# A change to a kernel

A Trainium2 kernel in Tile for eight cores. Each change is traced through the code before it is run; then its result is given, and at the end why.

## The inputs

From the reference program:

~~~python
D_MODEL = 1024
BATCH = 1
SEQ = 2048
DEPTH = 1
MIX_WIDTH = D_MODEL
ATT_WIDTH = MIX_WIDTH // 2
RWKV_WIDTH = MIX_WIDTH - ATT_WIDTH
HD_ATT = 64
H_ATT = ATT_WIDTH // HD_ATT
HD_RWKV = 64
H_RWKV = RWKV_WIDTH // HD_RWKV
Q_LORA = 256
KV_LATENT = 128
IDX_HEADS = 8
IDX_DIM = 64
TOPK_MAX = 256
Q_BLOCK = 128
NUM_BUCKETS = 32
MAX_DISTANCE = 128
DECAY_LORA = 64
AAA_LORA = 64
GATE_LORA = 160
GN_EPS = 64e-5
ATT_COLS = Q_LORA + KV_LATENT + IDX_DIM + IDX_HEADS
RWKV_COLS = 3 * RWKV_WIDTH + DECAY_LORA + AAA_LORA + GATE_LORA
IN_COLS = ATT_COLS + RWKV_COLS
D_FF = -(-8 * D_MODEL // 768) * 256
NORM_EPS = 1e-6
kernel_name = "hybrid_dsa_rwkv7_sandwich_adaln"
~~~

The reference program's inputs, by name, type and shape, before any split over the cores:

~~~text
x: bfloat16 [1, 2048, 1024]
c: bfloat16 [1, 1024]
rel_bias: bfloat16 [32, 8]
ada_w: bfloat16 [1, 1024, 6144]
ada_b: bfloat16 [1, 6144]
mix_pre_norm: bfloat16 [1, 1024]
mix_post_norm: bfloat16 [1, 1024]
ffn_pre_norm: bfloat16 [1, 1024]
ffn_post_norm: bfloat16 [1, 1024]
w_in: bfloat16 [1, 1024, 2280]
q_norm: bfloat16 [1, 256]
w_uq: bfloat16 [1, 256, 8, 64]
w_idx_q: bfloat16 [1, 256, 8, 64]
kv_norm: bfloat16 [1, 128]
idx_k_norm: bfloat16 [1, 64]
w_uk: bfloat16 [1, 8, 128, 64]
w_uv: bfloat16 [1, 8, 128, 64]
mu_shift: bfloat16 [1, 1824]
w0: bfloat16 [1, 512]
w_decay_up: bfloat16 [1, 64, 512]
a0: bfloat16 [1, 512]
w_aaa_up: bfloat16 [1, 64, 512]
w_gate_up: bfloat16 [1, 160, 512]
k_k: bfloat16 [1, 512]
k_a: bfloat16 [1, 512]
r_k: bfloat16 [1, 8, 64]
ln_x_gain: bfloat16 [1, 512]
ln_x_bias: bfloat16 [1, 512]
w_out: bfloat16 [1, 1024, 1024]
w_ffn_gate: bfloat16 [1, 1024, 2816]
w_ffn_up: bfloat16 [1, 1024, 2816]
w_ffn_down: bfloat16 [1, 2816, 1024]
~~~

## The kernel

This version passes the check below. Parts that the changes do not touch are left out, as marked.

~~~python
import contextlib
import ml_dtypes
import numpy as np
import concourse.bass as bass
import concourse.tile as tile
from concourse import mybir
from concourse.libnrt import PhysicalAddress, get_dma_mask_from_physical, logical_to_physical_core_id
from concourse.kernels.custom_comms.mesh import tile_mesh_allgather_device, tile_mesh_alltoall_device
F32 = mybir.dt.float32
BF = mybir.dt.bfloat16
FH = mybir.dt.float16
FR = mybir.dt.float32r
AF = mybir.ActivationFunctionType
OP = mybir.AluOpType
AX = mybir.AxisListType
GROUPS = [list(range(8))]
ALL8 = ("core_a", "core_b", "hbm")
NBIS = 13
DFF = 2816
NFT = DFF // 128
def input_shard_spec():
    return {"ada_w": (None, None, ALL8), "ada_b": (None, ALL8)}
def _t5_bucket(rel):
    nf = np.maximum(rel, 1).astype(np.float32)
    large = 16 + (np.log(nf / np.float32(16)) / np.float32(np.log(8.0)) * np.float32(16)).astype(np.int32)
    return np.where(rel < 16, rel, np.minimum(large, 31))
def _consts():
    p = np.arange(128)
    hh, ii = p // 16, p % 16
    cols = {}
    cols["ident"] = np.eye(128)
    dup = np.zeros((128, 128))
    dup[p % 64, p] = 1
    cols["dup"] = dup
    cols["blk1"] = blk = (p[:, None] // 64 == p[None] // 64).astype(np.float64)
    cols["mlow"] = blk * (p[:, None] > p[None])
    cols["mup"] = blk * (p[:, None] < p[None])
    cols["mupi"] = blk * (p[:, None] <= p[None])
    D = np.zeros((128, 8, 128))
    for j in range(8):
        D[p, j, 16 * j + ii] = 1
    cols["D"] = D.reshape(128, 1024)
    cols["R"] = D.transpose(2, 1, 0).reshape(128, 1024)
    E = np.zeros((128, 16))
    E[p, p % 16] = 1
    cols["E"] = E
    F = np.zeros((128, 8))
    F[p, p // 16] = 1
    cols["F"] = F
    hs = np.zeros((128, 2))
    hs[p, p // 64] = 1
    cols["hsel"] = hs
    sel = np.zeros((128, 2, 64))
    for par in range(2):
        sel[64 * par + np.arange(64), par, np.arange(64)] = 1
    cols["sel"] = sel.reshape(128, 128)
    cols["ones"] = np.ones((128, 128))
    off, n = {}, 0
    for k, v in cols.items():
        off[k] = (n, v.shape[1])
        n += v.shape[1]
    arr = np.concatenate(list(cols.values()), 1).astype(np.float32)
    return arr, off
class Arena:
    def __init__(self, pool, base, size):
        self.pool, self.cur, self.end, self.tags = pool, base, base + size, {}
    def __call__(self, shape, dt, name, tag=None, bufs=1, size=0):
        tag = tag or name
        if tag not in self.tags:
            n = mybir.dt.size(dt)
            for d in shape[1:]:
                n *= d
            n = max(size, (n + 31) // 32 * 32)
            self.tags[tag] = self.cur, bufs
            self.cur += n * bufs
            assert self.cur <= self.end, (name, self.cur, self.end)
        off, bufs = self.tags[tag]
        return self.pool.tile(shape, dt, name=name, tag=tag, bufs=bufs, offset=off)
def kernel(tc, ins, outs):
    with contextlib.ExitStack() as es:
        _kernel(tc, ins, outs, es)
def _kernel(tc, ins, outs, es):
    nc = tc.nc
    pid = nc.sync.partition_id()
    V, S, G, PE = nc.vector, nc.scalar, nc.gpsimd, nc.tensor
    dma = nc.sync.dma_start
    def mm(out, lhsT, rhs, start, stop):
        PE.matmul(out, lhsT, rhs, start=start, stop=stop, skip_group_check=True)
    carr, coff = _consts()
    cdram = nc.inline_tensor(carr.astype(ml_dtypes.bfloat16), name="kconst_b")
    c32 = np.zeros((128, 54), np.float32)
    c32[:, :16] = np.arange(16)
    c32[:, 16:48] = 2.0 ** -np.arange(32)
    c32[:, 48:54] = [256.0, 1536.5, 1.0, -1.0, 0.0, 1.0]
    cdram32 = nc.inline_tensor(c32, name="kconst_f")
    rtab = np.zeros((8, 128, 2), np.float32)
    for r in range(8):
        rtab[r, :, 0] = r
        rtab[r, :, 1] = float(r > 0)
    rdram = nc.inline_tensor(rtab, name="kconst_r")
    v = np.arange(383)
    rel = 255 - v
    oh = np.zeros((32, 383), np.float32)
    oh[_t5_bucket(np.maximum(rel, 0)), v] = 1
    oh[31, :] -= 1
    ohdram = nc.inline_tensor(oh.astype(ml_dtypes.bfloat16), name="kconst_oh")
    big = es.enter_context(tc.sbuf_pool(name="big", bufs=1))
    pp = es.enter_context(tc.psum_pool(name="pp", bufs=1))
    KB = 1024
    cp = Arena(big, 0 * KB, 44 * KB)
    attw = Arena(big, 44 * KB, 28 * KB)
    qsE = Arena(big, 72 * KB, 12 * KB)
    qs = Arena(big, 84 * KB, 56 * KB)
    qsB = Arena(big, 178 * KB, 28 * KB)
    rkA = Arena(big, 72 * KB, 8 * KB)
    rkB = Arena(big, 80 * KB, 28 * KB)
    rkP = Arena(big, 80 * KB, 8 * KB)
    rkC = Arena(big, 92 * KB, 16 * KB)
    scA = Arena(big, 108 * KB, 32 * KB)
    early = Arena(big, 140 * KB, 38 * KB)
    ew = Arena(big, 178 * KB, 12 * KB)
    ixS = Arena(big, 116 * KB, 8 * KB)
    ixr = Arena(big, 124 * KB, 4 * KB)
    ck = Arena(big, 194 * KB, 12 * KB)
    cr = Arena(big, 140 * KB, 28 * KB)
    cs = Arena(big, 168 * KB, 30 * KB)
    cr1 = Arena(big, 168 * KB, 10 * KB)
    wk2 = Arena(big, 128 * KB, 12 * KB)
    fwA = Arena(big, 140 * KB, 25 * KB)
    fwX = Arena(big, 108 * KB, 16 * KB)
    fwW = Arena(big, 165 * KB, 40 * KB)
    fwD = Arena(big, 72 * KB, 55 * KB)
    fwO = Arena(big, 44 * KB, 28 * KB)
    fwP = Arena(big, 128 * KB, 12 * KB)
    PSB = {"ps": (0, 4), "wide": (0, 2), "acc": (8192, 1), "tp": (10240, 1), "r": (12288, 2), "acc2": (12288, 1), "tp2": (14336, 1)}
    def ps(tag="ps", dt=F32):
        off, bufs = PSB[tag]
        n = (512 if dt == F32 else 1024) * (2 if tag == "wide" else 1)
        return pp.tile([128, n], dt, name="ps_" + tag, tag=tag, bufs=bufs, offset=off)
    pos = {}
    def load_rows(part, dst, names, q):
        n = 0
        for name in names:
            src = ins[name]
            if len(src.shape) == 3:
                src = src.rearrange("o h d -> o (h d)")
            ln = src.shape[1]
            full, rem = ln // 128, ln % 128
            if full:
                q.dma_start(out=dst[n:n + full, :], in_=src[:, 0:full * 128].rearrange("o (a p) -> (o a) p", p=128))
            if rem:
                q.dma_start(out=dst[n + full:n + full + 1, 0:rem], in_=src[:, full * 128:ln])
            pos[name] = (part, n)
            n += full + (1 if rem else 0)
        return n
    crow = qs([14, 128], BF, "crow")
    load_rows(0, crow, ["c"], nc.sync)
    kb = cp([128, carr.shape[1]], BF, "kb")
    dma(out=kb[:, 0:256], in_=cdram[:, 0:256])
    nc.scalar.dma_start(out=crow[8:14, :], in_=ins["ada_b"].rearrange("o (a p) -> (o a) p", p=128))
    tabw = cp([1, 8], F32, "tabw")
    V.memset(tabw[:], 0.0)
    S.activation(tabw[:, 0:1], tabw[:, 1:2], AF.Exp)
    ada = qs([128, 8, 768], BF, "ada")
    adv = ins["ada_w"][0].rearrange("(k p) c -> p k c", p=128)
    for kt in range(0, 8, 2):
        dma(out=ada[:, kt:kt + 2, :], in_=adv[:, kt:kt + 2, :])
    vrow = [cp([128, 128], BF, f"vrow{i}") for i in range(2)]
    for i in range(2):
        G.memset(vrow[i][:], 0.0)
    load_rows(0, vrow[0], ["mix_pre_norm", "idx_k_norm", "kv_norm", "q_norm"], nc.sync)
    xc = qs([128, 2, 1024], BF, "xc")
    xi = cp([128, 2, 1024], BF, "xi")
    xcv = ins["x"].rearrange("o (r t p) d -> p (o r) t d", r=8, t=2)
    xiv = ins["x"].rearrange("o (t q r) d -> q t (o r) d", t=2, r=8)
    for t in range(2):
        dma(out=xc[:, t, :], in_=xcv[:, bass.ds(pid, 1), t, :].rearrange("q o d -> q (o d)"))
    watt = qs([128, 8, 456], BF, "watt")
    win = ins["w_in"][0].rearrange("(k p) c -> p k c", p=128)
    dma(out=watt[:, 0:4, 8:456], in_=win[:, 0:4, 0:448])
    kf = cp([128, c32.shape[1]], F32, "kf")
    rt = cp([128, 2], F32, "rt")
    xp = cp([8, 128], BF, "xp")
    wuq = qsE([128, 2, 512], BF, "wuq")
    wuk = qsE([128, 8, 64], BF, "wuk")
    rb = qsE([32, 8], BF, "rb")
    ohw = qsE([32, 376], BF, "ohw")
    rbw = qsE([32, 16 * 129], BF, "rbw")
    V.memset(rbw[:], 0.0)
    ones32 = qs([128, 128], F32, "ones32")
    V.memset(ones32[:], 1.0)
    wiq = qs([128, 2, 512], BF, "wiq")
    wrk = early([128, 8, 1824], BF, "wrk")
    wdu = early([128, 512], BF, "wdu")
    wgu = early([128, 2, 512], BF, "wgu")
    wuv = attw([128, 8, 64], BF, "wuv")
    def K(name):
        a, n = coff[name]
        return kb[:, a:a + n]
    identb = K("ident")
    id32 = cp([128, 128], F32, "id32")
    V.tensor_copy(id32[:], identb)
    ident32 = id32[:]
    ident16 = cp([128, 128], FH, "ident16")
    V.tensor_copy(ident16[:], identb)
    smask = cp([128, 1024], BF, "smask")
    G.memset(smask[:], 1.0)
    G.memset(smask[:].rearrange("p (c t) -> p c t", t=64)[:, :, 0], 0.0)
    nhalf = cp([128, 16], F32, "nhalf")
    G.memset(nhalf[:], -0.5)
    def rsqrt(out, in_):
        n = 1
        for d in in_.shape[1:]:
            n *= d
        G.tensor_tensor(out, in_, nhalf[:in_.shape[0], :n], op=OP.pow)
    def C(name, i=0, n=1):
        part, o = pos[name]
        return cv[:, 128 * part + o + i:128 * part + o + i + n]
    def row_stat(src, npart, ncol, inv_n, eps, out, tag):
        junk = cp([128, 1024], BF, "junk", bufs=1)
        S.activation(junk[:npart, :ncol], src, AF.Square, accum_out=out)
        V.tensor_scalar(out, out, inv_n, eps, op0=OP.mult, op1=OP.add)
        rsqrt(out, out)
    def rst(tag="rs", bufs=4):
        return cp([128, 1], F32, tag, bufs=bufs)
    def norm_x(xt, tag):
        rs = rst(tag, 1)
        row_stat(xt, 128, 1024, 1.0 / 1024, 1e-6, rs[:], tag)
        xn = qsB([128, 1024], F32, "xn" + tag)
        V.tensor_scalar(xn[:], xt, rs[:], None, op0=OP.mult)
        return xn
    pst = ps("ps", BF)
    PE.transpose(pst[:, :14], crow[:], identb[0:14, 0:14])
    ccol = cp([128, 14], F32, "ccol")
    V.tensor_copy(ccol[:], pst[:, :14])
    th = cp([128, 8], F32, "th")
    S.activation(th[:], ccol[:, 0:8], AF.Tanh, scale=0.5)
    sc32 = cp([128, 8], F32, "sc32")
    V.scalar_tensor_tensor(sc32[:], th[:], 1.0, ccol[:, 0:8], op0=OP.add, op1=OP.mult)
    V.tensor_scalar(sc32[:], sc32[:], 0.5, None, op0=OP.mult)
    schl = cp([128, 8, 2], FH, "schl")
    V.tensor_copy(schl[:, :, 0], sc32[:])
    V.tensor_tensor(schl[:, :, 1], sc32[:], schl[:, :, 0], op=OP.subtract)
    psm = ps()
    for kt in range(8):
        for j in range(6):
            mm(psm[:, 2 * j:2 * j + 2], ada[:, kt, 128 * j:128 * j + 128], schl[:, kt, :], kt == 0 and j == 0, kt == 7)
    mod_my = cp([128, 6], F32, "mod_my")
    V.tensor_reduce(mod_my[:], psm[:, 0:12].rearrange("p (j t) -> p j t", t=2), axis=AX.X, op=OP.add)
    V.tensor_tensor(mod_my[:], mod_my[:], ccol[:, 8:14], op=OP.add)
    V.tensor_copy(watt[0:1, 4:6, 8], mod_my[0:1, 0:2])
    dma(out=watt[:, 4:8, 8:456], in_=win[:, 4:8, 0:448])
    mod = cp([128, 8, 6], F32, "mod")
    tile_mesh_allgather_device(tc, mod[:], mod_my[:], "R p f -> S p R f", replica_groups=GROUPS)
    modv = mod[:].rearrange("p r j -> p (r j)")
    V.tensor_copy(xi[0:1, :, 0:4], mod[0:1, 0:2, 0:4])
    V.tensor_copy(xp[0:1, 0:4], mod[0:1, 0, 0:4])
    for t in range(2):
        dma(out=xi[:, t, :], in_=xiv[:, t, bass.ds(pid, 1), :].rearrange("q o d -> q (o d)"))
# ... lines 260 to 279 left out
    def load_cv(part):
        pst2 = ps("tp", BF)
        PE.transpose(pst2[:, :128], vrow[part][:], identb)
        V.tensor_copy(cv[:, 128 * part:128 * part + 128], pst2[:, :128])
        if part == 0:
            V.tensor_copy(cvb[:], pst2[:, :16])
# ... lines 286 to 319 left out
    pik = ps("tp")
# ... lines 321 to 349 left out
        p3 = ps("tp", FH)
# ... lines 351 to 473 left out
    def bcast_rows(col, nm):
        o = cp([128, 1024], BF, nm)
        for q in range(2):
            p = ps()
            for k in range(4):
                dg = cp([128, 128], FH, "dg", bufs=2)
                V.tensor_scalar(dg[:], identb, col[:, 4 * q + k:4 * q + k + 1], None, op0=OP.mult)
                mm(p[:, 128 * k:128 * k + 128], K("ones"), dg[:], True, True)
            S.copy(o[:, 512 * q:512 * q + 512], p[:])
        return o
    gmv = bcast_rows(g_m, "gmv")
    gfv = bcast_rows(g_f, "gfv")
    def proj(i, m):
        p = ps("r")
        for kt in range(8):
            mm(p[:m, 0:257], wrk[:, kt, 128 * i:128 * i + m], hc_hi[:, kt, :], kt == 0, kt == 7)
        return p
    omu = cp([128, 15], F32, "omu")
    V.tensor_scalar(omu[:], C("mu_shift", 0, 15), -1.0, 1.0, op0=OP.mult, op1=OP.add)
    def shifted(i, m, out):
        p = proj(i, m)
        s1 = ew([128, 257], F32, "s1", bufs=1)
        S.activation(s1[:m], p[:m, 0:257], AF.Copy, scale=C("mu_shift", i)[:m])
        V.scalar_tensor_tensor(out, p[:m, 1:257], omu[:m, i:i + 1], s1[:m, 0:256], op0=OP.mult, op1=OP.add)
# ... lines 498 to 512 left out
    GC = cp([128, 4, 4], F32, "GC")
# ... lines 514 to 519 left out
    CD = -0.5 * float(np.exp(-0.5))
# ... lines 521 to 525 left out
    L = rkB(A4, F32, "L")
# ... lines 527 to 561 left out
    G.tensor_tensor(f2(lp), f2(L), f2(ld), op=OP.subtract)
# ... lines 563 to 585 left out
    G.tensor_tensor(c4(Bh), c4(Btl), gcb, op=OP.mult)
    G.tensor_tensor(c4(Kh), c4(Kt), gcb, op=OP.mult)
    for a in range(4):
        V.tensor_scalar(rkk[:, a, :], r_[:, a, :], C("r_k", a), None, op0=OP.mult)
    G.tensor_tensor(f2(rkk), f2(rkk), f2(k2), op=OP.mult)
# ... lines 591 to 608 left out
    PQ = rkP([64, 4, 8, 128], BF, "PQ")
    DG = cr([128, 2, 8, 64], BF, "DG")
# ... lines 611 to 620 left out
    def v4(p):
        return p[:].rearrange("p (a n) -> p a n", a=4)
    P4 = [128, 4, 128]
    grp = {}
    def chunk_group(cpi, par):
# ... lines 626 to 630 left out
        def four(f):
            p = ps(ptag)
            for a in range(4):
                f(p[:, 128 * a:128 * a + 128], a)
            return p
        def masked(lh, rh, mask, dst, eng=V):
            p = four(lambda o, a: mm(o, sl(lh, a), sl(rh, a), True, True))
            if eng is G:
                S.copy(dst[:], v4(p))
                G.tensor_tensor(dst[:], dst[:], K(mask).unsqueeze(1).to_broadcast(P4), op=OP.mult)
            else:
                V.tensor_tensor(dst[:], v4(p), K(mask).unsqueeze(1).to_broadcast(P4), op=OP.mult)
            return dst
        gi = 2 * cpi + par
        NT = masked(Btl, At, "mup", cr(P4, BF, "NT0", bufs=2))
        N = cr(P4, BF, "N0", bufs=2)
# ... lines 647 to 651 left out
        X = crx(P4, BF, f"X{cpi}", bufs=4)
# ... lines 653 to 658 left out
        for k in range(6):
# ... lines 660 to 665 left out
            X = Xn
            if k < 5:
# ... lines 668 to 670 left out
                if k < 4:
# ... lines 672 to 674 left out
                    N = Nn
                NT = NTn
# ... lines 677 to 691 left out
                mm(p[0:64, 128 * a + 64:128 * a + 128], tk("K", a)[rows], tk("V", a)[rows], False, False)
                mm(p[0:64, 128 * a + 64:128 * a + 128], tk("B", a)[rows], X[rows, a, 64:128], False, True)
            S.copy(hsel(PQ), pv)
        FT = rkC([64, 4, 128], BF, f"FT{gi}")
        p = ps(ptag)
        for a in range(4):
            mm(p[0:64, 128 * a:128 * a + 128], X[:, a, 0:64], RbT[:, a, :], True, False)
            mm(p[0:64, 128 * a:128 * a + 128], K("sel")[:, 64 * par:64 * par + 64], Rt[:, a, 128 * cpi:128 * cpi + 128], False, True)
        S.copy(FT[:], p[0:64].rearrange("p (a n) -> p a n", a=4))
        grp[cpi, par] = (X, RbT, RkT, FT)
    def chunk_pair(cpi):
        gens = [chunk_group(cpi, par) for par in range(2)]
        while gens:
            for g in list(gens):
                if next(g, 1):
                    gens.remove(g)
    chunk_pair(0)
    Sj = ixS([128, 2, 8, 128], FR, "Sj")
    for t in range(2):
        sE = cp([128, 8, 16], BF, "sE", bufs=2)
        G.tensor_tensor(sE[:], K("E").unsqueeze(1).to_broadcast([128, 8, 16]), sgs[t][:].unsqueeze(2).to_broadcast([128, 8, 16]), op=OP.mult)
        p4 = ps("tp")
        mm(p4[:, 0:8], sE[:].rearrange("p h i -> p (h i)"), K("F"), True, True)
        sgc = cp([128, 8], F32, "sgc", bufs=2)
        V.tensor_copy(sgc[:], p4[:, 0:8])
        V.tensor_tensor(Sj[:, t], K("D").rearrange("p (j q) -> p j q", j=8), sgc[:].unsqueeze(2).to_broadcast([128, 8, 128]), op=OP.mult)
    scA.tags.update(pen=(108 * KB, 1), sc2=(116 * KB, 1), cjunk=(124 * KB, 1), score0=(128 * KB, 1), score1=(132 * KB, 1))
    pen = scA([128, 2, 1024], F32, "pen")
    itmp = scA([128, 1024], F32, "itmp", tag="score0")
    G.iota(itmp[:], pattern=[[1, 1024]], base=0, channel_multiplier=0, allow_small_or_imprecise_dtypes=True)
    itm2 = scA([128, 1024], F32, "itm2", tag="score1", size=8 * KB)
    G.iota(itm2[:], pattern=[[1, 1024]], base=0, channel_multiplier=-8, allow_small_or_imprecise_dtypes=True)
    V.tensor_scalar(pen[:, 0, :], itmp[:], -1e-30, None, op0=OP.mult)
    V.tensor_scalar(itmp[:], itmp[:], 1024.0, -1e-30, op0=OP.add, op1=OP.mult)
    V.tensor_scalar(itm2[:], itm2[:], rt[:, 0:1], -1e30, op0=OP.is_gt, op1=OP.mult)
    V.tensor_tensor(pen[:, 1, :], itmp[:], itm2[:], op=OP.add)
    def keyaps(base, k0, n):
        r = []
        k = k0
        while k < k0 + n:
            if k % 256 == 0 and k0 + n - k >= 256:
                m = (k0 + n - k) // 256
                r.append((k - k0, 256 * m, kvg[:, k // 256:k // 256 + m, base:base + 256]))
                k += 256 * m
            else:
                r.append((k - k0, 128, kvg[:, k // 256, base + k % 256:base + k % 256 + 128]))
                k += 128
        return r
    score = [scA([128, 1024 * (t + 1)], F32, f"score{t}") for t in range(2)]
    maskn = [attw([128, 1024 * (t + 1)], BF, f"maskn{t}") for t in range(2)]
    Bs = cp([128, 2], F32, "Bs")
    def idx_scores(t):
        bnd = cp([128, 4], F32, f"bnd{t}")
        nch = 2 * (t + 1)
        for c in range(nch):
            scps = ps("acc" if c % 2 == 0 else "tp")
            js = [j for j in range(7, -1, -1) if 128 * (8 * t + j + 1) > 512 * c]
            for j in js:
                n = min(512, 128 * (8 * t + j + 1) - 512 * c)
                p = ps()
                for o, w, ap in keyaps(512, 512 * c, n):
                    mm(p[:, o:o + w], iqT[:, t, j, :], ap, o == 0, False)
                for o, w, ap in keyaps(512, 512 * c, n):
                    mm(p[:, o:o + w], iqlo[:, t, j, :], ap[0:64], False, True)
                rhi = ixr([128, 512], FR, "rhi", bufs=2)
                S.activation(rhi[:, :n], p[:, :n], AF.Relu)
                mm(scps[:, :n], Sj[:, t, j, :], rhi[:, :n], j == js[0], j == js[-1])
            V.tensor_reduce(bnd[:, c:c + 1], scps[:], axis=AX.X, op=OP.max, apply_absolute_value=True)
            diag = c >= 2 * t
            pc = pen[:, 1 if diag else 0, 512 * (c % 2):512 * (c % 2) + 512]
            V.tensor_tensor(score[t][:, 512 * c:512 * c + 512], scps[:], pc, op=OP.add)
        B = Bs[:, t:t + 1]
        V.tensor_reduce(B, bnd[:, 0:nch], axis=AX.X, op=OP.max)
        V.tensor_scalar(B, B, 1.01, 1e-20, op0=OP.mult, op1=OP.add)
    idx_scores(0)
    bj0 = Arena(big, 204 * KB, 2 * KB)
    bs0 = Arena(big, 190 * KB, 4 * KB)
    def bisect(t):
        ZE, ZS = 1e-26, 2.0 ** -88
        nk = 1024 * (t + 1)
        na = 1024 * t
        nd = nk - na
        n1 = lambda nm: cp([128, 1], F32, f"{nm}{t}")
        tt_, cnt, sgn, u0, u1, z, sc, w, kth = [n1(nm) for nm in ("tt_", "cnt", "sgn", "u0", "u1", "z", "sc", "w", "kth")]
        B = Bs[:, t:t + 1]
        stp = cp([128, 32], F32, f"stp{t}")
        def junk():
            return scA([128, 2048], BF, "cjunk1", tag="cjunk") if t else bj0([128, 1024], BF, "cjunk0")
        def count():
            jk = junk()
            if t:
                jka = scA([128, 2048], BF, "cjunk2", tag="sc2")
                S.activation(jka[:, :na], score[t][:, nd:], AF.Sign, bias=tt_[:], scale=-1.0, accum_out=sgn[:])
            V.tensor_scalar(jk[:, :nd], score[t][:, :nd], tt_[:], 0.0, op0=OP.is_ge, op1=OP.add, accum_out=cnt[:])
            if t:
                V.scalar_tensor_tensor(cnt[:], cnt[:], 2.0, sgn[:], op0=OP.mult, op1=OP.subtract)
        lim = 512.0 - na if t else 256.0
        V.memset(tt_[:], ZE)
        count()
        V.tensor_scalar(u0[:], cnt[:], lim, None, op0=OP.is_ge)
        V.tensor_scalar(tt_[:], B, 0.5, ZE, op0=OP.mult, op1=OP.add)
        V.tensor_scalar(tt_[:], tt_[:], u0[:], -ZE, op0=OP.mult, op1=OP.add)
        count()
        V.tensor_scalar(u1[:], cnt[:], lim, None, op0=OP.is_ge)
        V.tensor_tensor(z[:], u1[:], u0[:], op=OP.is_gt)
        V.tensor_scalar(sc[:], z[:], -1.0, 1.0, op0=OP.mult, op1=OP.add)
        V.tensor_scalar(sc[:], sc[:], B, None, op0=OP.mult)
        V.scalar_tensor_tensor(sc[:], z[:], ZS, sc[:], op0=OP.mult, op1=OP.add)
        V.tensor_scalar(w[:], u1[:], 0.5, 0.75, op0=OP.mult, op1=OP.add)
        V.tensor_scalar(w[:], w[:], u0[:], -0.5, op0=OP.mult, op1=OP.add)
        V.tensor_tensor(tt_[:], w[:], sc[:], op=OP.mult)
        scl, inv, half = n1("scl"), n1("inv"), n1("half")
        V.tensor_scalar(inv[:], z[:], -1.0, 1.0, op0=OP.mult, op1=OP.add)
        V.tensor_scalar(inv[:], inv[:], B, None, op0=OP.mult)
        V.scalar_tensor_tensor(inv[:], z[:], 1e-30, inv[:], op0=OP.mult, op1=OP.add)
        V.reciprocal(scl[:], inv[:])
        V.tensor_tensor(tt_[:], tt_[:], scl[:], op=OP.mult)
        V.tensor_tensor(sc[:], sc[:], scl[:], op=OP.mult)
        a16 = scA([128, 2048], FH, "a16_1", tag="sc2") if t else bs0([128, 1024], FH, "a16_0", tag="sc2_0", size=4 * KB)
        lo6, hi6 = n1("lo6"), n1("hi6")
        V.tensor_scalar(lo6[:], inv[:], -60000.0, None, op0=OP.mult)
        V.tensor_scalar(hi6[:], inv[:], 60000.0, None, op0=OP.mult)
        V.tensor_scalar(score[t][:], score[t][:], lo6[:], hi6[:], op0=OP.max, op1=OP.min)
        V.tensor_scalar(a16[:, :nk], score[t][:], scl[:], None, op0=OP.mult)
        V.tensor_scalar(stp[:], kf[:, 16:48], sc[:], None, op0=OP.mult)
        for it in range(2, NBIS):
            jk = scA([128, 2048], FH, "cjunk1h", tag="cjunk") if t else bj0([128, 1024], FH, "cjunk0h", tag="cjunk0")
            V.tensor_scalar(jk[:, :nk], a16[:, :nk], tt_[:], 0.0, op0=OP.is_ge, op1=OP.add, accum_out=cnt[:])
            V.tensor_scalar(cnt[:], cnt[:], 256.0, -0.5, op0=OP.is_ge, op1=OP.add)
            V.scalar_tensor_tensor(tt_[:], cnt[:], stp[:, it - 1:it], tt_[:], op0=OP.mult, op1=OP.add)
        def finish():
            V.tensor_tensor(tt_[:], tt_[:], stp[:, NBIS - 1:NBIS], op=OP.add)
            V.scalar_tensor_tensor(half[:], tt_[:], -1.0, tt_[:], op0=OP.mult, op1=OP.max)
            V.tensor_scalar(half[:], half[:], 2.0 ** -10, 2.0 ** -23, op0=OP.mult, op1=OP.add)
            V.tensor_tensor(tt_[:], tt_[:], half[:], op=OP.add)
            V.tensor_tensor(tt_[:], tt_[:], inv[:], op=OP.mult)
            jk = junk()
            V.tensor_scalar(jk[:, :nk], score[t][:], tt_[:], 0.0, op0=OP.is_ge, op1=OP.add, accum_out=cnt[:])
            sc2 = scA([128, 2048], F32, "sc2_1", tag="sc2") if t else bs0([128, 1024], F32, "sc2_0", tag="sc2_0")
            V.scalar_tensor_tensor(sc2[:, :nk], jk[:, :nk], -1e32, score[t][:], op0=OP.mult, op1=OP.add)
            v8 = cp([128, 8], F32, f"v8_{t}")
            V.max(v8[:], sc2[:, :nk])
            V.tensor_scalar(cnt[:], cnt[:], -1.0, 255.0, op0=OP.mult, op1=OP.add)
            V.tensor_scalar(cnt[:], cnt[:], 0.0, 7.0, op0=OP.max, op1=OP.min)
            oh8 = cp([128, 8], F32, f"oh8_{t}")
            V.scalar_tensor_tensor(oh8[:], kf[:, 0:8], cnt[:], v8[:], op0=OP.is_equal, op1=OP.mult)
            V.tensor_reduce(kth[:], oh8[:], axis=AX.X, op=OP.add)
            if t == 0:
                V.tensor_scalar(kth[0:32, :], inv[0:32, :], -30000.0, None, op0=OP.mult)
            V.tensor_scalar(maskn[t][:], score[t][:], kth[:], -1e30, op0=OP.is_lt, op1=OP.mult)
        return finish
    bisect(0)()
    idx_scores(1)
    finish1 = bisect(1)
    chunk_pair(1)
    XB = cs([64, 8, 128], BF, "XB", bufs=2)
    G.memset(XB[:, :, 64:128], 0.0)
    G.tensor_copy(XB[:, :, 0:64], ident32[0:64, 0:64].unsqueeze(1).to_broadcast([64, 8, 64]))
    for c in range(4):
        XBn = cs([64, 8, 128], BF, "XB", bufs=2)
        for hf in range(2):
            p = ps("r")
            pv = p[0:64].rearrange("p (a n) -> p a n", a=4)
            mm(pv[:, :, 64:128], identb[0:64, 0:64], PQ[:, c, 4 * hf:4 * hf + 4, 64:128], True, False)
            for h in range(4 * hf, 4 * hf + 4):
                mm(p[0:64, 128 * (h - 4 * hf):128 * (h - 4 * hf) + 128], PQ[:, c, h, 0:64], XB[:, h, :], False, True)
            S.copy(XBn[:, 4 * hf:4 * hf + 4, :], pv)
        XB = XBn
    st_my = cs([64, 2, 8, 64], BF, "st_my")
    p = ps("r", BF)
    for h in range(8):
        PE.transpose(p[0:64, 64 * h:64 * h + 64], XB[:, h, 0:64], identb[0:64, 0:64])
    S.copy(st_my[:, 0].rearrange("p h n -> p (h n)"), p[0:64, 0:512])
    G.tensor_copy(st_my[:, 1], XB[:, :, 64:128])
    stg = cs([64, 8, 1024], BF, "stg")
    tile_mesh_allgather_device(tc, stg[:], st_my[:].rearrange("p a h n -> p (a h n)"), "R p f -> S p R f", replica_groups=GROUPS)
    Sall = cs([64, 8, 512], BF, "Sall")
    G.memset(Sall[:, 0, :], 0.0)
    G.tensor_copy(Sall[:, 1, :], stg[:, 0, 512:1024])
    for R in range(1, 7):
        p = ps("r")
        mm(p[0:64, :], identb[0:64, 0:64], stg[:, R, 512:1024], True, False)
        for h in range(8):
            mm(p[0:64, 64 * h:64 * h + 64], stg[:, R, 64 * h:64 * h + 64], Sall[:, R, 64 * h:64 * h + 64], False, True)
        S.copy(Sall[:, R + 1, :], p[0:64, :])
    Sc = rkB([64, 4, 512], BF, "Sc", tag="lp")
    V.tensor_copy(Sc[:, 0, :], Sall[:, bass.ds(V.partition_id(), 1), :].rearrange("p o n -> p (o n)"))
    for c in range(3):
        p = ps("r")
        mm(p[0:64, :], identb[0:64, 0:64], PQ[:, c, :, 64:128], True, False)
        for h in range(8):
            mm(p[0:64, 64 * h:64 * h + 64], PQ[:, c, h, 0:64], Sc[:, c, 64 * h:64 * h + 64], False, True)
        S.copy(Sc[:, c + 1, :], p[0:64, :])
    yr_my = cp([128, 8, 4, 32], BF, "yr_my")
    pys = []
    gn = Arena(big, 198 * KB, 6 * KB)
    for cpi in range(2):
        p = ps("r")
        for h in range(8):
            a, par = h // 2, h % 2
            X, RbT, RkT, FT = grp[cpi, par]
            mm(p[:, 64 * h:64 * h + 64], RkT[:, a, :], tokV[:, cpi, a, 64 * par:64 * par + 64], True, False)
            mm(p[:, 64 * h:64 * h + 64], RbT[:, a, :], X[:, a, 64:128], False, False)
            for e in range(2):
                mm(p[64 * e:64 * e + 64, 64 * h:64 * h + 64], FT[:, a, 64 * e:64 * e + 64], Sc[:, 2 * cpi + e, 64 * h:64 * h + 64], False, e == 1)
        pys.append(p)
    for cpi in range(2):
        p = pys[cpi]
        p8 = p[:].rearrange("p (h i) -> p h i", h=8)
        mean = cp([128, 8], F32, "gmean", bufs=2)
        V.tensor_reduce(mean[:], p8, axis=AX.X, op=OP.add, negate=True)
        V.tensor_scalar(mean[:], mean[:], 1.0 / 64, None, op0=OP.mult)
        yc = gn([128, 8, 64], F32, "yc1") if cpi else cs([128, 8, 64], F32, "yc", tag="stg")
        V.tensor_tensor(yc[:], p8, mean[:].unsqueeze(2).to_broadcast([128, 8, 64]), op=OP.add)
        sq = gn([128, 8, 64], F32, "sq1") if cpi else cs([128, 8, 64], F32, "sq", tag="Sall")
        S.activation(sq[:], yc[:], AF.Square)
        va = cp([128, 8], F32, "gva", bufs=2)
        V.tensor_reduce(va[:], sq[:], axis=AX.X, op=OP.add)
        V.tensor_scalar(va[:], va[:], 1.0 / 64, 64e-5, op0=OP.mult, op1=OP.add)
        rsqrt(va[:], va[:])
        yn = gn([128, 8, 64], FH, "yn1") if cpi else cs([128, 8, 64], FH, "yn", tag="XB")
        V.tensor_tensor(yn[:], yc[:], va[:].unsqueeze(2).to_broadcast([128, 8, 64]), op=OP.mult)
        pt = ps("r", FH)
        for a in range(4):
            PE.transpose(pt[:, 128 * a:128 * a + 128], yn[:, 2 * a:2 * a + 2, :].rearrange("p h i -> p (h i)"), ident16[:])
        y = gn([128, 4, 128], FH, "y1") if cpi else cs([128, 4, 128], FH, "y", tag="st_my")
        for a in range(4):
            S.activation(y[:, a, :], pt[:, 128 * a:128 * a + 128], AF.Identity, bias=C("ln_x_bias", a), scale=C("ln_x_gain", a))
        V.tensor_tensor(y[:], y[:], bv[:, :, 128 * cpi:128 * cpi + 128], op=OP.add)
        V.tensor_tensor(yr_my[:, :, :, 16 * cpi:16 * cpi + 16].rearrange("p s a m -> p a m s"), y[:].rearrange("p a (m s) -> p a m s", s=8), gT[:, :, 128 * cpi:128 * cpi + 128].rearrange("p a (m s) -> p a m s", s=8), op=OP.mult)
    yrT = cp([128, 8, 4, 32], BF, "yrT")
    tile_mesh_alltoall_device(tc, yrT[:].rearrange("p s a m -> p s (a m)"), yr_my[:].rearrange("p s a m -> p s (a m)"), replica_groups=GROUPS)
    yrc = attw([128, 4, 256], BF, "yrc")
    G.tensor_copy(yrc[:].rearrange("p a (s m) -> p a s m", s=8), yrT[:].rearrange("p s a m -> p a s m"))
    oT = attw([128, 8, 256], FH, "oT")
    yT = attw([128, 4, 256], BF, "yT")
    osbs = []
    JY = 4
    def attention(t, j):
        nb = 8 * t + j + 1
        n = 128 * nb
        nu = t + 1
        nms = cp([128, 2], F32, "nms", bufs=3)
        if t and j >= JY:
            G.tensor_copy(nms[0:1, :], yrc[0:1, 0, 0:2])
        sms = cp([128, 2], F32, "sms", bufs=3)
        sfx = ""
        ops = ps("acc" + sfx)
        for un in range(nu):
            k0 = 1024 * un
            nk = min(1024, n - k0)
            p = ps("wide")
            for c0 in range(0, nk, 512):
                w = min(512, nk - c0)
                for o, ww, ap in keyaps(0, k0 + c0, w):
                    mm(p[:, c0 + o:c0 + o + ww], qaT[:, t, j, :], ap, o == 0, False)
                b0 = max(n - 256, k0 + c0, 0)
                b1 = k0 + c0 + w
                if b1 > b0:
                    mm(p[:, b0 - k0:b1 - k0], ident16[:], Bt[:, b0 - (n - 256):b1 - (n - 256)], False, False)
                mm(p[:, c0:c0 + w], K("R")[:, 128 * j:128 * j + 128], maskn[t][:, k0 + c0:k0 + c0 + w], False, True)
            V.tensor_reduce(nms[:, un:un + 1], p[:, 0:nk], axis=AX.X, op=OP.max, negate=True)
            pr = wk2([128, 1024], FH, "pr", bufs=3)
            S.activation(pr[:, 0:nk], p[:, 0:nk], AF.Exp, bias=nms[:, un:un + 1], accum_out=sms[:, un:un + 1])
            pt = ps("tp" + sfx, FH)
            for b in range(nk // 128):
                PE.transpose(pt[:, 128 * b:128 * b + 128], pr[:, 128 * b:128 * b + 128], ident16[:])
            pT = wk2([128, 1024], FH, "pT", bufs=3)
            if (2 * j + un) % 3:
                V.tensor_copy(pT[:, 0:nk], pt[:, 0:nk])
            else:
                S.copy(pT[:, 0:nk], pt[:, 0:nk])
            for b in range(nk // 128):
                kb_ = k0 // 128 + b
                mm(ops[:, 128 * un:128 * un + 128], pT[:, 128 * b:128 * b + 128], kvg[:, kb_ // 2, 256 + 128 * (kb_ % 2):384 + 128 * (kb_ % 2)], un == 0 and b == 0, b == nk // 128 - 1)
        osb = cp([128, 128], FH, "osb", bufs=6)
        osbs.append(osb)
        wn = cp([128, 2], F32, "wn", bufs=3)
        if nu == 1:
            V.reciprocal(wn[:, 0:1], sms[:, 0:1])
            V.tensor_scalar(osb[:], ops[:, 0:128], wn[:, 0:1], None, op0=OP.mult)
        else:
            nm = cp([128, 1], F32, "nm", bufs=3)
            V.tensor_reduce(nm[:], nms[:], axis=AX.X, op=OP.min)
            S.activation(wn[:], nms[:], AF.Exp, bias=nm[:], scale=-1.0)
            V.tensor_tensor(sms[:], sms[:], wn[:], op=OP.mult)
            V.tensor_reduce(nm[:], sms[:], axis=AX.X, op=OP.add)
            V.reciprocal(nm[:], nm[:])
            V.tensor_scalar(wn[:], wn[:], nm[:], None, op0=OP.mult)
            o0 = cp([128, 128], F32, "o0", bufs=2)
            S.activation(o0[:], ops[:, 0:128], AF.Copy, scale=wn[:, 0:1])
            V.scalar_tensor_tensor(osb[:], ops[:, 128:256], wn[:, 1:2], o0[:], op0=OP.mult, op1=OP.add)
        if j % 4 == 3:
            pt = ps("tp" + sfx, FH)
            for q in range(4):
                PE.transpose(pt[:, 128 * q:128 * q + 128], osbs[q][:], ident16[:])
            S.activation(oT[:, :, 128 * t + 16 * j - 48:128 * t + 16 * j + 16].rearrange("p h (q i) -> p h q i", q=4), pt[:, 0:512].rearrange("p (q h i) -> p h q i", q=4, h=8), AF.Copy, scale=C("kv_norm"))
            del osbs[:]
    def out_heads(t):
        for a in range(4):
            p = ps()
            for e in range(2):
                mm(p[64 * e:64 * e + 64, 0:128], wuv[:, 2 * a + e, :], oT[:, 2 * a + e, 128 * t:128 * t + 128], True, True)
            S.copy(yT[:, a, 128 * t:128 * t + 128], p[:, 0:128])
    for j in range(3):
        attention(0, j)
    finish1()
    for j in range(3, 8):
        attention(0, j)
    out_heads(0)
    x1 = fwA([128, 2, 1024], F32, "x1")
    hfT = fwA([128, 8, 256], FH, "hfT")
    wo = ins["w_out"][0].rearrange("(k p) c -> p k c", p=128)
    wots = []
    for k in range(0, 8, 2):
        wot = fwX([128, 2, 1024], BF, "wot", bufs=4)
        dma(out=wot[:], in_=wo[:, k:k + 2, :])
        wots.append(wot)
    def post(pq, resid, gv, out):
        ss = cp([128, 2], F32, "ss2", bufs=2)
        junk = cp([128, 1024], BF, "junk", bufs=1)
        for q in range(2):
            S.activation(junk[:, 0:512], pq[q][:], AF.Square, accum_out=ss[:, q:q + 1])
        tmps = [fwA([128, 512], F32, "tmp", bufs=2) for q in range(2)]
        for q in range(2):
            V.tensor_tensor(tmps[q][:], pq[q][:], gv[:, 512 * q:512 * q + 512], op=OP.mult)
        V.tensor_tensor(ss[:, 0:1], ss[:, 0:1], ss[:, 1:2], op=OP.add)
        V.tensor_scalar(ss[:, 0:1], ss[:, 0:1], 1.0 / 1024, 1e-6, op0=OP.mult, op1=OP.add)
        r = rst("rsp", 2)
        rsqrt(r[:], ss[:, 0:1])
        for q in range(2):
            V.scalar_tensor_tensor(out[:, 512 * q:512 * q + 512], tmps[q][:], r[:], resid[:, 512 * q:512 * q + 512], op0=OP.mult, op1=OP.add)
    def mix_out(t):
        ptag = "ps" if t else "r"
        pmx = [ps(ptag), ps(ptag)]
        for k in range(8):
            l = yT[:, k, 128 * t:128 * t + 128] if k < 4 else yrc[:, k - 4, 128 * t:128 * t + 128]
            for q in range(2):
                mm(pmx[q][:], l, wots[k // 2][:, k % 2, 512 * q:512 * q + 512], k == 0, k == 7)
        post(pmx, xi[:, t, :], gmv, x1[:, t, :])
        rs = rst("rsx", 2)
        row_stat(x1[:, t, :], 128, 1024, 1.0 / 1024, 1e-6, rs[:], "rsx")
        xn = fwA([128, 1024], FH, "x1n")
        V.tensor_scalar(xn[:], x1[:, t, :], rs[:], None, op0=OP.mult)
        p = ps(ptag, FH)
        for k in range(8):
            PE.transpose(p[:, 128 * k:128 * k + 128], xn[:, 128 * k:128 * k + 128], ident16[:])
        for k in range(8):
            if k % 2:
                V.tensor_scalar(hfT[:, k, 128 * t:128 * t + 128], p[:, 128 * k:128 * k + 128], s_f[:, k:k + 1], modv[:, 24 + k:25 + k], op0=OP.mult, op1=OP.add)
            else:
                S.activation(hfT[:, k, 128 * t:128 * t + 128], p[:, 128 * k:128 * k + 128], AF.Identity, scale=s_f[:, k:k + 1], bias=modv[:, 24 + k:25 + k])
    mix_out(0)
    wgv = ins["w_ffn_gate"][0].rearrange("(k p) c -> p k c", p=128)
    wuv_ = ins["w_ffn_up"][0].rearrange("(k p) c -> p k c", p=128)
    wdv = ins["w_ffn_down"][0].rearrange("(k p) c -> p k c", p=128)
    actT = fwD([128, NFT, 256], FH, "actT")
    def after_yr(T):
        G.tensor_copy(T, yrT[0:1, 7, 0, 0:8])
    gus, wds = [], []
    def load_gu(f, gated):
        gus.append([fwW([128, 8, 256], BF, nm, tag="ws", bufs=10) for nm in ("wg2", "wu2")])
        for w2, wv in zip(gus[-1], (wgv, wuv_)):
            if gated:
                after_yr(w2[0:1, 0, 0:8])
            dma(out=w2[:], in_=wv[:, :, 128 * f:128 * f + 256])
    def load_d(f, gated):
        wd2 = fwD([128, 2, 1024], BF, "wd2", tag="wd2", bufs=11)
        if gated:
            after_yr(wd2[0:1, 0, 0:8])
        (G.dma_start if gated else dma)(out=wd2[:], in_=wdv[:, f:f + 2, :])
        wds.append(wd2)
    for f in range(0, 10, 2):
        load_gu(f, True)
        load_d(f, True)
    load_d(10, True)
    for f in range(12, NFT, 2):
        load_d(f, False)
    for f in range(10, NFT, 2):
        load_gu(f, False)
    def gate_up(f, c0, nc_, ptag="ps"):
        wg2, wu2 = gus[f // 2]
        e = f % 2
        p = ps(ptag)
        for kt in range(8):
            mm(p[:, 0:nc_], wg2[:, kt, 128 * e:128 * e + 128], hfT[:, kt, c0:c0 + nc_], kt == 0, kt == 7)
        for kt in range(8):
            mm(p[:, 256:256 + nc_], wu2[:, kt, 128 * e:128 * e + 128], hfT[:, kt, c0:c0 + nc_], False, kt == 7)
        sl_ = fwA([128, 256], F32, "sl_", bufs=3)
        S.activation(sl_[:, :nc_], p[:, 0:nc_], AF.Tanh, scale=0.5)
        V.scalar_tensor_tensor(sl_[:, :nc_], sl_[:, :nc_], 1.0, p[:, 0:nc_], op0=OP.add, op1=OP.mult)
        V.scalar_tensor_tensor(actT[:, f, c0:c0 + nc_], sl_[:, :nc_], 0.5, p[:, 256:256 + nc_], op0=OP.mult, op1=OP.mult)
    def down(f, t, pf):
        for q in range(2):
            mm(pf[q][:], actT[:, f, 128 * t:128 * t + 128], wds[f // 2][:, f % 2, 512 * q:512 * q + 512], f == 0, f == NFT - 1)
    attention(1, 0)
    attention(1, 1)
    attention(1, 2)
    attention(1, 3)
    attention(1, 4)
    attention(1, 5)
    attention(1, 6)
    attention(1, 7)
    NF0 = 10
    NFL = NFT - 10
    out_heads(1)
    mix_out(1)
    for f in range(NF0):
        gate_up(f, 0, 128, "r")
    pf0 = [ps("acc"), ps("tp")]
    for f in range(NF0):
        down(f, 0, pf0)
    for f in range(NF0):
        gate_up(f, 128, 128)
    for f in range(NF0, NFL):
        gate_up(f, 0, 256)
        down(f, 0, pf0)
    for f in range(NFL, NFT):
        gate_up(f, 0, 128)
        down(f, 0, pf0)
    og = [[fwO([128, 8, 512], BF, "og00"), fwO([128, 8, 512], BF, "og01")], [fwO([128, 8, 512], BF, "og10"), fwP([128, 8, 512], BF, "og11")]]
    for q in range(2):
        G.tensor_copy(og[1][q][0:1, 0, 0:8], hfT[0:1, 0, 248:256])
        G.memset(og[1][q][:], 0.0)
    ob0 = fwA([128, 1024], BF, "ob0", tag="x1n")
    post(pf0, x1[:, 0, :], gfv, ob0[:])
    for f in range(NFL, NFT):
        gate_up(f, 128, 128)
    pf1 = [ps("r"), ps("r")]
    for q in range(2):
        for f in range(NFT):
            mm(pf1[q][:], actT[:, f, 128:256], wds[f // 2][:, f % 2, 512 * q:512 * q + 512], f == 0, f == NFT - 1)
    ov = outs[0].rearrange("o (t q r) d -> q t (o r) d", t=2, r=8)
    def broadcast(t, ob):
        with tc.collective(replica_groups=GROUPS, shared_outs=[og[t][0][:], og[t][1][:]], sems=2) as cc:
            for q in range(2):
                cc.remote_dma_broadcast_einops(og[t][q][:], ob[:, 512 * q:512 * q + 512], remote_sem=cc.sems[q], repeat="R p f -> S p R f")
            for q in range(2):
                cc.wait_inc(cc.sems[q], 16, acquire=[og[t][q][:]])
    def send_to_root(t, ob):
        with tc.collective(replica_groups=GROUPS, shared_outs=[og[t][0][:], og[t][1][:]], sems=2) as cc:
            for arm in tc.SwitchCoreId([mybir.EngineType.Pool], n=256):
                rank = arm.logical % 8
                phys = [logical_to_physical_core_id(arm.logical - rank + r, arm.node_id_4, trn_type="TRN2") for r in range(8)]
                masks = [get_dma_mask_from_physical(p, phys[0]) for p in phys]
                root = PhysicalAddress.from_phys(phys[0], node_id=arm.node_id_4)
                for q in range(2):
                    cc.remote_dma(og[t][q][:, rank, :], ob[:, 512 * q:512 * q + 512], remote_sem=cc.sems[q], pid=root.pnc, routing_id=root.rid, dma_engine_mask=masks[rank])
                if rank == 0:
                    for q in range(2):
                        cc.wait_inc(cc.sems[q], sum(bin(m).count("1") for m in masks), acquire=[og[t][q][:]])
# ... lines 1143 to 1151 left out
~~~

## The check

Each version is built for the chip and then run in the instruction-level simulator with its race detector on. The run must end, and the outputs must be finite and agree with the reference within bounds. A version can fail by a data race, a semaphore race, a deadlock, NaN or inf, wrong values, a read of memory that it has not written, or a refusal by the build. The simulator fills memory that was never written with NaN and refuses most reads of bytes that still belong to an earlier tile. Tile gives a tile its slot at its first write; tiles of one tag take their slots in the order in which the code first writes them, while other ready work may be reordered; a deadlock over slots is found when the kernel is built.

## Change 1, to the kernel above

~~~diff
--- before.py
+++ after.py
@@ -819,13 +819,15 @@
             V.tensor_scalar(jk[:, :nk], a16[:, :nk], tt_[:], 0.0, op0=OP.is_ge, op1=OP.add, accum_out=cnt[:])
             V.tensor_scalar(cnt[:], cnt[:], 256.0, -0.5, op0=OP.is_ge, op1=OP.add)
             V.scalar_tensor_tensor(tt_[:], cnt[:], stp[:, it - 1:it], tt_[:], op0=OP.mult, op1=OP.add)
-        def finish():
+        def finish(after=None):
             V.tensor_tensor(tt_[:], tt_[:], stp[:, NBIS - 1:NBIS], op=OP.add)
             V.scalar_tensor_tensor(half[:], tt_[:], -1.0, tt_[:], op0=OP.mult, op1=OP.max)
             V.tensor_scalar(half[:], half[:], 2.0 ** -10, 2.0 ** -23, op0=OP.mult, op1=OP.add)
             V.tensor_tensor(tt_[:], tt_[:], half[:], op=OP.add)
             V.tensor_tensor(tt_[:], tt_[:], inv[:], op=OP.mult)
             jk = junk()
+            if after is not None:
+                G.tensor_copy(jk[0:1, 0:1], after[0:1, 0:1])
             V.tensor_scalar(jk[:, :nk], score[t][:], tt_[:], 0.0, op0=OP.is_ge, op1=OP.add, accum_out=cnt[:])
             sc2 = scA([128, 2048], F32, "sc2_1", tag="sc2") if t else bs0([128, 1024], F32, "sc2_0", tag="sc2_0")
             V.scalar_tensor_tensor(sc2[:, :nk], jk[:, :nk], -1e32, score[t][:], op0=OP.mult, op1=OP.add)
@@ -995,7 +997,7 @@
             S.copy(yT[:, a, 128 * t:128 * t + 128], p[:, 0:128])
     for j in range(3):
         attention(0, j)
-    finish1()
+    finish1(osbs[-1])
     for j in range(3, 8):
         attention(0, j)
     out_heads(0)
~~~

### Trace

1. Hunk one gives `finish` a parameter `after` and, when it is given, adds `G.tensor_copy(jk[0:1, 0:1], after[0:1, 0:1])` between `jk = junk()` and the full `V.tensor_scalar(jk[:, :nk], ...)`. It touches the tile `cjunk1` (tag `cjunk`, arena scA, 124 KB, bufs 1) and reads one element of `after`. Hunk two changes `finish1()` to `finish1(osbs[-1])`, which touches an `osb` tile (cp, tag `osb`, bufs 6, FH). The call `bisect(0)()` keeps `after=None` and is unchanged.

2. What is `osbs[-1]` at the call? `osbs = []` stands before `attention`. The loop `for j in range(3): attention(0, j)` appends at j = 0, 1, 2. `del osbs[:]` runs only under `if j % 4 == 3`, so not yet. The list holds three tiles, and the last is that of j = 2. No IndexError arises.

3. Is that element written before the read? With t = 0, nu = 1, so `V.tensor_scalar(osb[:], ops[:, 0:128], wn[:, 0:1], ...)` writes all of `osb`, including [0, 0], earlier in code order. Tile makes the Pool copy wait on that Vector write.

4. Could the `osb` slot be reused too early? The tag has 6 buffers. j = 0..2 take the first three slots, j = 3, 4, 5 the next three, and j = 6 the slot of j = 0. The slot of j = 2 may be wanted again by t = 1, j = 0. By then its readers are the transposes at j = 3 and the new Pool copy. The release depends on all accessors, so a later tile that takes this slot waits for the Pool copy, which itself needs only j = 2's result.

5. Is the instruction legal? Source FH in SBUF, destination BF in SBUF, one partition starting at 0, one element each. Both operands are SBUF, so the ban on Pool access to PSUM is not touched. Two-byte elements at even starts satisfy alignment. A dtype change in a copy is a conversion; the kernel already does `G.tensor_copy(XB[:, :, 0:64], ident32...)` across dtypes, and here too the types are both floating point.

6. Which tile is `jk`? For t = 1 `junk()` returns `scA([128, 2048], BF, "cjunk1", tag="cjunk")`, 4096 bytes at 124 KB up to 128 KB. The tag is already pinned by `scA.tags.update`, so no space grows. The first write of this tile was the Vector count; now it is the Pool copy, so the slot is claimed there. The previous tile of the tag is the last `cjunk1h` of the loop, whose only access is a Vector write with `accum_out`. Its release lets the Pool copy take the slot, with a wait on the Vector engine.

7. Does any other tile hold those bytes? ixr lies at 124 KB to 128 KB with `rhi`, bufs 2. Its last use is in `idx_scores(1)`, before `bisect(1)` in code and feeding it through `score[1]`. The `cjunk1` counts already followed it. Later, `wots` in fwX at 108 KB to 124 KB and fwD at 72 KB to 127 KB overlap scA; `wot` ends at 124 KB, while `wd2` can reach into 124 KB and up. Those are first written after `finish1` in code, and the release of `cjunk1` now also includes the Pool access.

8. Does the Pool write survive as a wrong value? The next line writes `jk[:, :2048]` over all partitions, [0, 0] included, and `accum_out` comes from the comparison, not from old `jk`. The write-after-write from Pool to Vector is a tracked dependency on one tile, so the order holds. The masks and `kth` stay equal.

9. Can a cycle form? The new edges are: Vector `osb` of j = 2, then Pool copy, then Vector finish count. `attention(0, 2)` needs `maskn[0]`, `kvg`, `qaT`, `Bt`, and buffers `pr`, `pT` in wk2 at 128 KB to 140 KB. That region overlaps scA's `score0` at 128 KB and `score1` at 132 KB to 140 KB.

10. Does this overlap bite? wk2 assigns `pr` 2048 bytes times 3 from 128 KB to 134 KB, and `pT` from 134 KB to 140 KB. `score1` is 8192 bytes, 132 KB to 140 KB, and is read by finish1 itself: `score[t][:]` in the count, in `sc2` and in `maskn[1]`. So `pr` slot 2 (132 KB to 134 KB) and every `pT` slot lie in `score1`.

11. Follow `attention(0, 0)`: `pT` slot 0 at 134 KB cannot be written until `score1` is released. The release depends on all accessors, the last being `V.tensor_scalar(maskn[t][:], score[t][:], kth[:], ...)` in finish1. The earlier version could meet this because finish1's Vector work depended on nothing in attention, so it could be scheduled ahead while `pT` waited.

12. Trace the new chain. `pT` of j = 0 waits for the release of `score1`. That release waits for finish1's count and mask. The count waits for the Pool copy, since both write `jk`. The Pool copy waits for `osb` of j = 2, which needs `ops`, whose matmuls read `pT` of j = 2. That `pT` also lies in `score1`'s bytes (slot 2, 138 KB to 140 KB). The chain closes on itself. Reordering cannot break it, because each link is a data or slot dependency.

13. Is there an escape through smaller shapes? For j = 0, nk = 128, but the tile is allocated as [128, 1024] FH, and 134 KB falls inside `score1` for any column. `score1` is one tile of 2048 fp32, so no part is released early.

14. The weighing: values, operands, space and `osb` lifetime all hold. The slot cycle between `score1` and `pT` holds on every schedule and is met when slots are allocated at build. Forecast: the build should find a deadlock.

Verdict before the run: it deadlocks (chance of passing: 4 in 100).

### Result

The version deadlocked.

~~~text
concourse.bass_interp.DeadlockException: Deadlock detected!
Tile pT_2810 (needed by I-2811, InstTensorCopy from kernel.py::965) is waiting for a slot of tag 'pT' (without tag= or offset=, a tile's tag is its name) of pool 'big' (bufs=3); live tiles on the bytes of that tag's free slots: score1_1614.
Tile ps_tp_2827 (needed by I-2828, InstMatmult from kernel.py::960) is waiting for a slot of tag 'tp' of pool 'pp' (bufs=1); all of that tag's slots are held by ps_tp_2808.
Tile pr_2888 (needed by I-2889, InstActivation from kernel.py::957) is waiting for a slot of tag 'pr' (without tag= or offset=, a tile's tag is its name) of pool 'big' (bufs=3); only 2 of that tag's slots are held (by pr_2825, pr_2847); live tiles on the bytes of that tag's free slots: score1_1614.
Tile ps_wide_2944 (needed by I-2945, InstMatmult from kernel.py::88) is waiting for a slot of tag 'wide' of pool 'pp' (bufs=2); all of that tag's slots are held by ps_wide_2883, ps_wide_2914.
Tile wg2_3188 (needed by I-3190, InstDMACopy from kernel.py::1059) is waiting for a slot of tag 'ws' of pool 'big' (bufs=10); all of that tag's slots are held by wg2_3130, wg2_3139, wg2_3148, wg2_3157, wg2_3166, wu2_3131, wu2_3140, wu2_3149, wu2_3158, wu2_3167.
If the tiles on a line above must be live at the same time, raise bufs= for their tag or give some of them another tag.
If tiles on the same bytes must be live at the same time, give one of them other bytes, for example with offset= or a larger ring window.
Core 0, ins I-2812, InstMatmult from kernel.py::88 deadlocked waiting for instruction I-2811, InstTensorCopy from kernel.py::965 to complete in instruction I-2812
Core 0, ins I-2816, InstTensorScalarPtr from kernel.py::974 deadlocked waiting for instruction I-2812, InstMatmult from kernel.py::88 to complete in instruction I-2816
Core 0, ins I-2829, InstMatmult from kernel.py::960 deadlocked waiting for instruction I-2828, InstMatmult from kernel.py::960 to start in instruction I-2829
[cut]
~~~

## Trying a fix

Step 12 already found this cycle. The message shows it at `attention(0, 0)`: pT_2810 waits for bytes of score1_1614, so matmul I-2812 and I-2816, the `osb` write, wait too, and `finish1(osbs[-1])` closes the ring. The message is cut. The repair needs an anchor in j = 2 upstream of `pT`: its `nms`.

~~~diff
--- before.py
+++ after.py
@@ -929,4 +929,5 @@
     yT = attw([128, 4, 256], BF, "yT")
     osbs = []
+    nmss = []
     JY = 4
     def attention(t, j):
@@ -937,4 +938,5 @@
         if t and j >= JY:
             G.tensor_copy(nms[0:1, :], yrc[0:1, 0, 0:2])
+        nmss.append(nms)
         sms = cp([128, 2], F32, "sms", bufs=3)
         sfx = ""
@@ -998,5 +1000,5 @@
     for j in range(3):
         attention(0, j)
-    finish1(osbs[-1])
+    finish1(nmss[-1])
     for j in range(3, 8):
         attention(0, j)
~~~

The `nms` of j = 2 needs its score matmuls and a `wide` slot, which the Exp of j = 0 frees through `pr` at 128 KB, outside `score1`. No `pT` is needed, so the count can run and `score1` be released. Column 0 is written before the read and the copied element is overwritten. The new reader only holds one of three `nms` slots until the Pool copy. The remaining risk is Pool order behind the exchange, which appears independent of `score1`. Chance of passing: 90 in 100.

The patched version passed the check.

The run confirms that the copy from `nmss[-1]` breaks the cycle; the patched version was not run on a chip. The patch cures the fault for the check, since the write of `nms` of j = 2 needs no `pT`. It gives up part of the change: the count now follows the j = 2 row maximum and no longer its finished `osb`. The forecast's view that the exchange "appears independent" of `score1` rests partly on left-out lines.

## Why change 1 failed

The deciding rule comes from the check's text, a slot is given at first write, and from the message's report of live bytes: a tile of another tag and arena holds back a first write on its bytes until its last accessor is done. Before the change, `finish1` needed nothing from attention, so it could run ahead and release `score1` while `pT` waited.

On a chip. The build stops while the instructions are being ordered, so no program exists and nothing reaches a chip.

The trace in hindsight. The forecast was right. Steps 10 to 12 decided it and hold: the byte overlap, the release of `score1` by `finish1`, and the way back through `osb`. One clause is too narrow: step 4 says that the Pool copy needs only j = 2's result, while by step 6 it also waits for the `cjunk` slot; the forecast does not rest on it. Step 12 followed `pT` of j = 2, whereas the first tile listed is that of j = 0, which step 11 had already found blocked. The deadlock does not test steps 5 and 8. The patched version keeps the overwritten element, which supports step 8, but its source is the F32 tile `nms`, not the FH source of step 5.

To carry over. When an added write makes a late step wait for another step's result, list the tiles that the late step releases and check by bytes, across all arenas, whether the producer of that result, or any step that it depends on, needs a slot there.
